# A change to a kernel

A Trainium2 kernel in raw Bass. Each change is traced through the code before it is run; then its result is given, and at the end why.

## The inputs

From the reference program:

~~~python
D_MODEL = 2048
BATCH = 1
SEQ = 128
DEPTH = 2
DEC_BATCH = 1
DEC_SEQ = 512
PAST_LEN = 128
GRID_W = 64
HEAD_DIM = 128
ATT_HEADS = 8
ATT_KV_HEADS = 2
ATT_WIDTH = ATT_HEADS * HEAD_DIM
KV_WIDTH = ATT_KV_HEADS * HEAD_DIM
CONV_WIDTH = D_MODEL // 4
GLA_HEADS = 4
GLA_DK = 64
GLA_DV = 128
GLA_KW = GLA_HEADS * GLA_DK
GLA_VW = GLA_HEADS * GLA_DV
GLA_RANK = 16
GLA_TAU = 16.0
GLA_CHUNK = 64
Q_BLOCK = 128
ROPE_THETA = 10000.0
EPS = 1e-6
MIX_WIDTH = ATT_WIDTH + CONV_WIDTH + GLA_VW
PROJ_SIZES = (ATT_WIDTH, KV_WIDTH, KV_WIDTH, ATT_WIDTH,
              CONV_WIDTH, CONV_WIDTH, CONV_WIDTH, CONV_WIDTH,
              GLA_KW, GLA_KW, GLA_VW, GLA_VW, 2 * GLA_RANK)
SPLIT_POINTS = tuple(int(s) for s in np.cumsum(PROJ_SIZES)[:-1])
IN_WIDTH = sum(PROJ_SIZES)
kernel_name = "hybrid_diffusion_prefix_trunk_step"
_drawn_inputs = setup_inputs
def setup_inputs(seed: int = 0) -> dict:
    key = jax.random.key(seed)
    ks = jax.random.split(key, 20)
    f32 = jnp.float32
    nrm = lambda k, s: jax.random.normal(k, s, f32)
    return {
        "x_prompt": nrm(ks[0], (BATCH, SEQ, D_MODEL)),
        "x_sample": nrm(ks[1], (DEC_BATCH, DEC_SEQ, D_MODEL)),
        "cache_k": nrm(ks[2], (DEC_BATCH, DEPTH, PAST_LEN, ATT_KV_HEADS, HEAD_DIM)),
        "cache_v": nrm(ks[3], (DEC_BATCH, DEPTH, PAST_LEN, ATT_KV_HEADS, HEAD_DIM)),
        "state_gla": 0.5 * nrm(ks[4], (DEC_BATCH, DEPTH, 2, GLA_HEADS, GLA_DK, GLA_DV)),
        "c": nrm(ks[5], (DEC_BATCH, D_MODEL)),
        "c_ctx": nrm(ks[6], (D_MODEL,)),
        "w_mod": 0.5 * nrm(ks[7], (DEPTH, D_MODEL, 3 * D_MODEL)) * D_MODEL ** -0.5,
        "b_mod": 0.01 * nrm(ks[8], (DEPTH, 3 * D_MODEL)),
        "norm_w": 1.0 + 0.02 * nrm(ks[9], (DEPTH, D_MODEL)),
        "w_in": nrm(ks[10], (DEPTH, D_MODEL, IN_WIDTH)) * D_MODEL ** -0.5,
        "q_norm_w": 1.0 + 0.02 * nrm(ks[11], (DEPTH, HEAD_DIM)),
        "k_norm_w": 1.0 + 0.02 * nrm(ks[12], (DEPTH, HEAD_DIM)),
        "conv_w": nrm(ks[13], (DEPTH, 3, CONV_WIDTH)) * 3 ** -0.5,
        "gla_a_up": nrm(ks[14], (DEPTH, 2, GLA_RANK, GLA_KW)) * GLA_RANK ** -0.5,
        "gla_a_bias": 0.1 * nrm(ks[15], (DEPTH, 2, GLA_KW)),
        "gla_norm_w": 1.0 + 0.02 * nrm(ks[16], (DEPTH, GLA_DV)),
        "w_out": nrm(ks[17], (DEPTH, MIX_WIDTH, D_MODEL)) * MIX_WIDTH ** -0.5,
        "final_norm_w": 1.0 + 0.02 * nrm(ks[18], (D_MODEL,)),
    }
def setup_inputs(seed=0):
    import zlib
    import numpy as np
    out = dict(_drawn_inputs(seed))
    spreads = {}
    factors = {'cache_k': 8.0,
     'cache_v': 8.0,
     'state_gla': 8.0,
     'q_norm_w': 8.0,
     'k_norm_w': 8.516,
     'gla_norm_w': 8.0,
     'final_norm_w': 8.019}
    for name, (base, spread) in spreads.items():
        noise = np.random.default_rng([zlib.crc32(name.encode()), seed]).standard_normal(out[name].shape)
        drawn = base * np.exp(spread * noise) if base else spread * noise
        out[name] = __import__('jax').numpy.asarray(drawn.astype(out[name].dtype))
    for name, factor in factors.items():
        out[name] = (out[name] * factor).astype(out[name].dtype)
    return out
~~~

## The kernel

This version passes the check below. Parts that the changes do not touch are left out, as marked.

~~~python
from contextlib import ExitStack
import numpy as np
import concourse.bass as bass
from concourse import mybir
F32 = mybir.dt.float32
F32R = mybir.dt.float32r
ALU = mybir.AluOpType
ACT = mybir.ActivationFunctionType
AX = mybir.AxisListType
P = 128
SEQ, DEC, PAST = 128, 512, 128
TOK = DEC + SEQ
TT = TOK // P
DEPTH = 2
D = 2048
KT = D // P
HD = 128
HEADS, KVH = 8, 2
GROUP = HEADS // KVH
KEYS = DEC + PAST
CH = 64
NCH = TOK // CH
DEC_CH = DEC // CH
GLA_H, DK, DV, RANK = 4, 64, 128, 16
PAIRS = GLA_H // 2
TAU = 16.0
GRID_W = 64
EPS = 1e-6
ATT_W, KV_W, CONV_W, GKW, GVW = HEADS * HD, KVH * HD, D // 4, GLA_H * DK, GLA_H * DV
CONV_T = CONV_W // P
SIZES = [ATT_W, KV_W, KV_W, ATT_W, CONV_W, CONV_W, CONV_W, CONV_W, GKW, GKW, GVW, GVW]
T_AQ, T_AK, T_AV, T_AG, T_CH, T_CB, T_CC, T_CG, T_GQ, T_GK, T_GV, T_GG, T_LR = [
    int(x) // P for x in np.cumsum([0] + SIZES)]
PLAIN = [(T_AQ, (T_AG - T_AQ) // 2, False), (T_CH, (T_CG - T_CH) // 2, False), (T_GQ, (T_GG - T_GQ) // 2, False)]
GATES = [(T_AG, (T_CH - T_AG) // 2, True), (T_CG, (T_GQ - T_CG) // 2, True), (T_GG, (T_LR - T_GG) // 2, True)]
RUNS = PLAIN + GATES
IN_PAIRS = sum(n for _, n, _ in RUNS)
OUT_PAIRS = KT // 2
MOD_T = 3 * KT
MOD_N = 512
MOD_CHUNKS = 3 * D // MOD_N
LR_W = 2 * RANK
R_BMOD, R_NORM, R_Q, R_K = 0, MOD_T, MOD_T + KT, MOD_T + KT + 1
R_CONV = R_K + 1
R_ABIAS = R_CONV + 3 * CONV_T
R_GNORM = R_ABIAS + 2 * PAIRS
ROWS = R_GNORM + 1
HALF = TOK // 2
AT = 512 - HALF
CLAMP = 40.0 * TAU
STATES = DEC_CH + 1 + SEQ // CH + 1
def state_at(z, chunk):
    if chunk < DEC_CH:
        return chunk if z == 0 else DEC_CH - 1 - chunk
    n = chunk - DEC_CH
    return DEC_CH + 1 + (n if z == 0 else SEQ // CH - 1 - n)
STEPS = [(n, DEC_CH - 1 - n) for n in range(DEC_CH - 1)] + [(DEC_CH + n, NCH - 1 - n) for n in range(SEQ // CH)]
NAMES = """rows_in x_in consts_in rows_turned vecs_ready head_ready embed_turned x_taken x_squared
# ... lines 59 to 69 left out
SEED = 1
SEEDED = """wmod_used0 wmod_used1 wmod_used2 wmod_used3 split0 split1 mod_half mod_acc k_normed kv_turned pv_done q_sq q_scaled gated
g_saved x_new0 x_new1 mod_taken taken0 taken1 pt_copied probs_made g_out g_tok g_ovar tile_done0 tile_done1
stored0 stored1 k_stat kv_stored q_rot prob_turned x_high0 x_high1 mod_summed g_state mod_step0 mod_step1""".split()
def backbone(nc, io):
    with ExitStack() as ctx:
        def sb(name, shape, dtype=F32, stack=ctx):
            return stack.enter_context(nc.sbuf_tensor(name, shape, dtype))
        s = {name: ctx.enter_context(nc.semaphore(name)) for name in NAMES}
        proj_dram = nc.dram_tensor("proj_scratch", [T_LR + 1, P, TOK], F32)
        x_dram = nc.dram_tensor("x_scratch", [P, KT, TOK], F32)
        ident = sb("ident", [P, P])
        rotate = sb("rotate", [P, P])
        ones = sb("ones", [P, P])
# ... lines 84 to 87 left out
        cond = sb("cond", [P, KT, 2])
# ... lines 89 to 93 left out
        raw = [sb(f"raw{i}", [P, KT, P]) for i in range(2)]
        high = [sb(f"high{i}", [P, KT, P], F32R) for i in range(2)]
        low = [sb(f"low{i}", [P, KT, P], F32R) for i in range(2)]
# ... lines 97 to 101 left out
            def ps_(name, shape, dtype=F32):
                return sb(name, shape, dtype, proj_space)
# ... lines 104 to 116 left out
            def mx(name, shape, dtype=F32, stack=mixers):
                return sb(name, shape, dtype, stack)
# ... lines 119 to 122 left out
                def at_(name, shape):
                    return mx(name, shape, F32, att)
# ... lines 125 to 140 left out
                def gl(name, shape):
                    return mx(name, shape, F32, gla)
# ... lines 143 to 153 left out
        psP = [ctx.enter_context(nc.psum_tensor(f"psP{i}", [P, 1024], F32)) for i in range(2)]
        psT = ctx.enter_context(nc.psum_tensor("psT", [P, 1024], F32))
        psO = ctx.enter_context(nc.psum_tensor("psO", [P, 1024], F32))
        per_layer = IN_PAIRS + OUT_PAIRS
        block = ctx.enter_context(nc.Block())
        def fence(eng, n):
            eng.drain().then_inc(s["phase_over"], 1)
            eng.wait_ge(s["phase_over"], 4 * n)
        @block.sync
        def _(sp):
# ... lines 164 to 178 left out
                        (R_ABIAS, io["gla_a_bias"][l].rearrange("z (j p) -> (z j) p", p=P)),
                        (R_GNORM, io["gla_norm_w"][l:l + 1])):
                    sp.dma_start(rows[at:at + src.shape[0], :], src).then_inc(s["rows_in"], 16)
            wm = io["w_mod"][0].rearrange("(k p) n -> p k n", p=P)
            with sp.Fori(0, MOD_CHUNKS) as i:
                for q in range(4):
                    sp.wait_ge(s[f"wmod_used{q}"], i + SEED)
                    sp.dma_start(wmod[q][:], wm[:, q * KT // 4:(q + 1) * KT // 4, bass.ds(i * MOD_N, MOD_N)])\
                        .then_inc(s[f"wmod_in{q}"], 16)
            def weights(w, first, pairs, occ):
                with sp.Fori(0, pairs) as i:
                    for slot in range(2):
                        sp.wait_ge(s[f"split{slot}"], occ + i + SEED)
                        sp.dma_start(raw[slot][:], w[:, :, bass.ds((i * 2 + slot) * P + first * P, P)])\
                            .then_inc(s[f"raw_in{slot}"], 16)
                    yield i
            for l in range(DEPTH):
                occ = l * per_layer
                w_in = io["w_in"][l].rearrange("(k p) n -> p k n", p=P)
                sp.wait_ge(s["phase_over"], 4 * (3 * l + 1))
                sp.dma_start(x_dram[:], xf[:]).then_inc(s["x_saved"], 16)
                before = 0
                for run, (first, pairs, _) in enumerate(RUNS):
                    for i in weights(w_in, first, pairs, occ + before):
                        if l + 1 < DEPTH:
                            nxt = io["w_mod"][l + 1].rearrange("(k p) n -> p k n", p=P)
                            for hf, used in enumerate(("mod_half", "mod_acc")):
                                sp.wait_ge(s[used], i + before + l * IN_PAIRS + SEED)
                                sp.dma_start(mraw[hf][:], nxt[:, hf * KT // 2:(hf + 1) * KT // 2,
                                                             bass.ds((i + before) * 2 * P, 2 * P)])\
                                    .then_inc(s[f"mraw_in{hf}"], 16)
                    before += pairs
                sp.wait_ge(s["split0"], occ + IN_PAIRS + SEED)
                sp.dma_start(raw[0][:, :, 0:LR_W], w_in[:, :, T_LR * P:T_LR * P + LR_W]).then_inc(s["lr_in"], 16)
                sp.wait_ge(s["phase_over"], 4 * (3 * l + 2))
                sp.dma_start(cos[:], io["cos"]).then_inc(s["rope_in"], 16)
                sp.dma_start(sin[:], io["sin"]).then_inc(s["rope_in"], 16)
# ... lines 216 to 238 left out
                sp.wait_ge(s["aup_clear"], l + 1)
                sp.dma_start(pair_mask[:], io["pair_mask"]).then_inc(s["mask_in"], 16)
                sp.dma_start(chunk_keep[:], io["chunk_keep"]).then_inc(s["mask_in"], 16)
                with sp.Fori(0, PAIRS) as pr:
                    sp.wait_ge(s["g_saved"], pr * 32 + l * 32 * PAIRS + SEED)
                    sp.dma_start(lr[:], proj_dram[T_LR, 0:LR_W, :]).then_inc(s["gla_in"], 16)
                    for z in range(2):
# ... lines 246 to 251 left out
                    for z in range(2):
                        sp.dma_start(states[:, z, 0, :], io["state_gla"][0, l, z].rearrange("h d v -> (h d) v")
                                     [bass.ds(pr * P, P), :]).then_inc(s["gla_in"], 16)
                w_out = io["w_out"][l].rearrange("(k p) n -> p k n", p=P)
                sp.wait_ge(s["lr_split"], l + 1)
                first_pair = True
                for i in weights(w_out, 0, OUT_PAIRS, occ + IN_PAIRS):
                    if first_pair:
                        sp.wait_ge(s["phase_over"], 4 * (3 * l + 3))
                        first_pair = False
                    for slot in range(2):
                        sp.wait_ge(s[f"x_new{slot}"], i + l * OUT_PAIRS + SEED)
                        sp.dma_start(old[slot], x_dram[:, bass.ds(i * 2 + slot, 1), :].rearrange("p a t -> p (a t)"))\
                            .then_inc(s[f"old_in{slot}"], 16)
            for i in range(TT):
                sp.wait_ge(s["y_taken"], KT)
                dst = io["y_sample"][0, i * P:(i + 1) * P, :] if i < TT - 1 else io["y_prompt"][0]
                sp.dma_start(dst, ytok[:, i, :]).then_inc(s["y_out"], 16)
            sp.wait_ge(s["y_out"], 16 * TT)
        @block.tensor
        def _(pe):
            def spread(out, lhsT, rhs, start=True, stop=True):
                pe.matmul(out[:, 0:512], lhsT, rhs[:, 0:512], start=start, stop=stop)
                return pe.matmul(out[:, 512:TOK], lhsT, rhs[:, 512:TOK], start=start, stop=stop)
# ... lines 276 to 278 left out
            pe.transpose(psO[:, 0:3 * KT], head_rows[:], ident[0:3 * KT, 0:3 * KT]).then_inc(s["rows_turned"], 1)
            pe.transpose(psT[:, 0:ROWS], rows[0:ROWS, :], ident[0:ROWS, 0:ROWS]).then_inc(s["rows_turned"], 1)
            pe.wait_ge(s["x_in"], 16 * TT)
            for k in range(KT):
# ... lines 283 to 287 left out
            for l in range(1, DEPTH):
                pe.wait_ge(s["rows_in"], 16 * (10 + 7 * l))
                pe.wait_ge(s["vecs_ready"], l)
                pe.transpose(psT[:, 0:ROWS], rows[0:ROWS, :], ident[0:ROWS, 0:ROWS]).then_inc(s["rows_turned"], 1)
            pe.wait_ge(s["head_ready"], 1)
            pe.wait_ge(s["vecs_ready"], DEPTH)
            with pe.Fori(0, MOD_CHUNKS // 2) as i:
                for half in range(2):
                    if half == 0:
                        pe.wait_ge(s["mod_taken"], i + SEED)
                    for q in range(4):
                        pe.wait_ge(s[f"wmod_in{q}"], i * 32 + (half * 16 + 16))
# ... lines 300 to 308 left out
                        mm = pe.matmul(psO[:, at:at + 2], mod_rows[half][:, j * P:(j + 1) * P], ident[0:2, 0:2],
                                       start=True, stop=True)
                    mm.then_inc(s["mod_turned"], 1)
            def project(slot):
                out = psP[slot]
                n = 0
                for k in range(KT):
                    for w, x in ((high, x_high), (high, x_low), (low, x_high)):
                        for half in range(2):
                            mm = pe.matmul(out[:, AT + half * HALF:AT + (half + 1) * HALF], w[slot][:, k, :],
                                           x[:, k, half * HALF:(half + 1) * HALF],
                                           start=(n == 0), stop=(n == 3 * KT - 1))
                        n += 1
                return mm
            def pair(i, occ):
                for slot in range(2):
                    pe.wait_ge(s[f"split{slot}"], i + occ + 1 + SEED)
                    pe.wait_ge(s[f"taken{slot}"], i + occ + SEED)
                    project(slot).then_inc(s[f"tile_done{slot}"], 1)
            for l in range(DEPTH):
                occ = l * per_layer
                fence(pe, 3 * l + 1)
                spread(psO, ones[:], sq_sum).then_inc(s["stat_summed"], 1)
                pe.wait_ge(s["x_split"], KT * (l + 1))
                before = 0
                for run, (first, pairs, _) in enumerate(RUNS):
                    with pe.Fori(0, pairs) as i:
                        pair(i, occ + before)
                        if l + 1 < DEPTH:
                            pe.wait_ge(s["mod_acc"], i + before + l * IN_PAIRS + 1 + SEED)
                            pe.wait_ge(s["mod_taken"], i + before + l * IN_PAIRS + MOD_CHUNKS // 2 + SEED)
                            for n in range(2):
                                for v in range(2):
                                    mm = pe.matmul(psT[:, 2 * n + v:2 * n + v + 1], macc[:, v, n * P:(n + 1) * P],
                                                   ones[:, 0:1], start=True, stop=True)
                            mm.then_inc(s["mod_summed"], 1)
                    before += pairs
                pe.wait_ge(s["lr_split"], l + 1)
                pe.wait_ge(s["taken0"], occ + IN_PAIRS + SEED)
                project(0).then_inc(s["lr_done"], 1)
                fence(pe, 3 * l + 2)
                with pe.Fori(0, KVH) as g:
# ... lines 351 to 353 left out
                    pe.wait_ge(s["gated"], hd0 + SEED)
                    spread(psO, ones[:], ksq).then_inc(s["k_stat"], 1)
                    pe.wait_ge(s["k_normed"], kv + 1 + SEED)
                    pe.matmul(psO[:, 0:DEC], rotate[:], kn[:, 0:DEC], start=True, stop=True).then_inc(s["k_rot"], 1)
                    pe.wait_ge(s["v_in"], kv * 16 + 16)
                    pe.wait_ge(s["ck_in"], kv * 16 + 16)
# ... lines 360 to 379 left out
                        def score(i):
                            pe.wait_ge(s["probs_made"], hd * TT + max(i - 1, 0) + SEED)
                            if i < TT - 1:
                                q = qr[:, i * P:(i + 1) * P]
                                pe.matmul(psP[i % 2][:, 0:512], q, keys[:, 0:512], start=True, stop=True)
                                mm = pe.matmul(psP[i % 2][:, 512:KEYS], q, keys[:, 512:KEYS], start=True, stop=True)
                            else:
                                mm = pe.matmul(psP[i % 2][:, 0:SEQ], qw[:, DEC:TOK], keys[:, KEYS:KEYS + SEQ],
                                               start=True, stop=True)
                            mm.then_inc(s["scored"], 1)
                        def turn(i):
                            pe.wait_ge(s["probs_scaled"], hd * TT + i + 1)
                            pe.wait_ge(s["pt_copied"], hd * TT + i + SEED)
                            for j in range(KEYS // P if i < TT - 1 else 1):
                                mm = pe.transpose(psT[:, j * P:(j + 1) * P], probs[i % 2][:, j * P:(j + 1) * P], ident[:])
                            mm.then_inc(s["prob_turned"], 1)
# ... lines 396 to 407 left out
                with pe.Fori(0, PAIRS) as pr:
# ... lines 409 to 461 left out
                    for hh in range(2):
                        pe.wait_ge(s["g_osq"], gp * 2 + hh + 1)
                        pe.wait_ge(s["g_ovar"], gp * 2 + hh + SEED)
                        spread(psO, ones[:], stage[hh]).then_inc(s["g_ostat"], 1)
                fence(pe, 3 * l + 3)
                pe.wait_ge(s["mix_split"], KT * (l + 1))
                with pe.Fori(0, OUT_PAIRS) as i:
                    pair(i, occ + IN_PAIRS)
            fence(pe, 3 * DEPTH + 1)
            spread(psO, ones[:], sq_sum).then_inc(s["stat_summed"], 1)
            for k in range(KT):
                pe.wait_ge(s["y_scaled"], k + 1)
# ... lines 474 to 478 left out
        @block.scalar
        def _(act):
            act.wait_ge(s["rows_turned"], 1)
            act.activation(head[:], psO[:, 0:3 * KT], ACT.Copy).then_inc(s["head_ready"], 1)
# ... lines 483 to 485 left out
            act.wait_ge(s["rows_turned"], 2)
            act.activation(vecs[:, 0, :], psT[:, 0:ROWS], ACT.Copy).then_inc(s["vecs_ready"], 1)
            for k in range(KT):
                act.wait_ge(s["embed_turned"], k + 1)
                act.activation(xf[:, k, :], psP[k % 2][:, 0:TOK], ACT.Copy).then_inc(s["x_taken"], 1)
            for l in range(1, DEPTH):
                act.wait_ge(s["rows_turned"], l + 2)
                act.activation(vecs[:, l, :], psT[:, 0:ROWS], ACT.Copy).then_inc(s["vecs_ready"], 1)
            with act.Fori(0, MOD_CHUNKS // 2) as i:
                for half in range(2):
# ... lines 496 to 501 left out
            def ln_exp(src, tmp, out, ready, n, ln_sem, exp_sem):
                act.wait_ge(s[ready], n + (SEED if ready in SEEDED else 0))
                act.activation(tmp, src, ACT.Ln).then_inc(s[ln_sem], 1)
                act.wait_ge(s[ln_sem], n)
                act.activation(out, tmp, ACT.Exp, scale=-0.5).then_inc(s[exp_sem], 1)
            for l in range(DEPTH):
# ... lines 508 to 572 left out
                        def prob(i):
                            width = KEYS if i < TT - 1 else SEQ
                            act.wait_ge(s["nm_ready"], hd * TT + i + 1)
                            act.wait_ge(s["prob_turned"], hd * TT + max(i - 1, 0) + SEED)
                            act.activation(probs[i % 2][:, 0:width], psP[i % 2][:, 0:width], ACT.Exp,
                                           bias=nm[:, i:i + 1], scale=qs[:, i:i + 1], accum_out=sums[:, i:i + 1])\
                                .then_inc(s["probs_made"], 1)
                        def take(i):
                            act.wait_ge(s["prob_turned"], hd * TT + i + 1 + SEED)
                            if i < TT - 1:
                                act.activation(probs_t[:, :, i * P:(i + 1) * P],
                                               psT[:, 0:KEYS].rearrange("p (a b) -> p a b", b=P), ACT.Copy)\
                                    .then_inc(s["pt_copied"], 1)
                            else:
                                act.activation(probs_p[:], psT[:, 0:P], ACT.Copy).then_inc(s["pt_copied"], 1)
# ... lines 588 to 634 left out
                with act.Fori(0, OUT_PAIRS) as i:
                    for slot in range(2):
                        act.wait_ge(s[f"x_new{slot}"], i + l * OUT_PAIRS + SEED)
                        act.wait_ge(s[f"tile_done{slot}"], i + occ + IN_PAIRS + 1 + SEED)
                        for v, part in ((0, slice(0, DEC)), (1, slice(DEC, TOK))):
                            a = act.activation(stage[slot][:, part], psP[slot][:, AT:AT + TOK][:, part], ACT.Identity,
# ... lines 641 to 650 left out
        def _(dve):
            dve.memset(ones[:], 1.0).then_inc(s["ones_set"], 1)
            for k in range(KT):
                dve.wait_ge(s["x_taken"], k + 1)
# ... lines 655 to 659 left out
                dve.wait_ge(s["x_squared"], 2 * k)
                dve.tensor_tensor(sq_sum[:], sq_sum[:], r_a[:], ALU.add).then_inc(s["x_squared"], 1)
            def refine(out, v, r0, tmp, exp_sem, n, step_sem, base, scale=None):
                dve.wait_ge(s[exp_sem], n)
                dve.scalar_tensor_tensor(tmp, r0, -0.5, r0, ALU.mult, ALU.mult).then_inc(s[step_sem], 1)
                dve.wait_ge(s[step_sem], base + 1)
                dve.tensor_tensor(tmp, tmp, v, ALU.mult).then_inc(s[step_sem], 1)
                dve.wait_ge(s[step_sem], base + 2)
                return dve.scalar_tensor_tensor(out, tmp, 1.5, r0, ALU.add, ALU.mult)
            def split_pair(i, occ):
                for slot in range(2):
                    dve.wait_ge(s[f"raw_in{slot}"], (i + occ) * 16 + 16)
                    dve.wait_ge(s[f"tile_done{slot}"], i + occ + SEED)
                    dve.tensor_copy(high[slot][:], raw[slot][:]).then_inc(s[f"high{slot}"], 1)
                    dve.wait_ge(s[f"high{slot}"], i + occ + 1)
                    dve.tensor_tensor(low[slot][:], raw[slot][:], high[slot][:].bitcast(F32), ALU.subtract)\
                        .then_inc(s[f"split{slot}"], 1)
            for l in range(DEPTH):
                occ = l * per_layer
                fence(dve, 3 * l + 1)
                dve.wait_ge(s["mod_taken"], MOD_CHUNKS // 2 + l * IN_PAIRS + SEED)
                dve.wait_ge(s["vecs_ready"], DEPTH)
                dve.tensor_tensor(mod[:], mod_raw[:, l], vecs[:, l, R_BMOD:R_BMOD + MOD_T].unsqueeze(2)
                                  .to_broadcast([P, MOD_T, 2]), ALU.add).then_inc(s["mod_added"], 1)
                dve.wait_ge(s["mod_added"], l + 1)
                dve.scalar_tensor_tensor(mod_a[:], mod[:, KT:2 * KT, :], 1.0, vecs[:, l, R_NORM:R_NORM + KT].unsqueeze(2)
                                         .to_broadcast([P, KT, 2]), ALU.add, ALU.mult).then_inc(s["mod_ready"], 1)
                dve.wait_ge(s["stat_summed"], l + 1)
                dve.tensor_scalar(r_a[:], psO[:, 0:TOK], 1.0 / D, EPS, ALU.mult, ALU.add).then_inc(s["stat_var"], 1)
                refine(rstd[:], r_a[:], r_b[:], sq_sum[:], "stat_exp", l + 1, "stat_rs", 3 * l)\
                    .then_inc(s["stat_rs"], 1)
                dve.wait_ge(s["stat_rs"], 3 * l + 3)
                with dve.Fori(0, KT // 2) as i:
# ... lines 693 to 697 left out
                    for slot in range(2):
                        dve.wait_ge(s[f"x_high{slot}"], n + 1 + SEED)
                        dve.tensor_tensor(x_low[:, bass.ds(i * 2 + slot, 1), :].rearrange("p a b -> p (a b)"), stage[slot][:],
                                          x_high[:, bass.ds(i * 2 + slot, 1), :].rearrange("p a b -> p (a b)").bitcast(F32),
                                          ALU.subtract).then_inc(s["x_split"], 1)
                before = 0
                for run, (first, pairs, _) in enumerate(RUNS):
                    with dve.Fori(0, pairs) as i:
                        split_pair(i, occ + before)
                        if l + 1 < DEPTH:
                            u = i + (before + l * IN_PAIRS)
                            dve.wait_ge(s["mod_summed"], u + SEED)
                            for n in range(KT):
                                hf, k = n // (KT // 2), n % (KT // 2)
                                if k == 0:
                                    dve.wait_ge(s[f"mraw_in{hf}"], u * 16 + 16)
                                for v in range(2):
                                    c = cond[:, n, v:v + 1]
                                    if n == 0:
                                        m = dve.tensor_scalar(macc[:, v, :], mraw[hf][:, k, :], c, None, ALU.mult)
                                    else:
                                        if v == 0:
                                            dve.wait_ge(s["mod_step0"], u * (KT - 1) + n + SEED)
                                        elif n == KT // 2:
                                            dve.wait_ge(s["mod_half"], u + 1 + SEED)
                                        else:
                                            dve.wait_ge(s["mod_step1"], u * (KT - 2) + (n if n < KT // 2 else n - 1) + SEED)
                                        m = dve.scalar_tensor_tensor(macc[:, v, :], mraw[hf][:, k, :], c,
                                                                     macc[:, v, :], ALU.mult, ALU.add)
                                    if v == 0 and n < KT - 1:
                                        m.then_inc(s["mod_step0"], 1)
                                    elif v == 1 and n == KT // 2 - 1:
                                        m.then_inc(s["mod_half"], 1)
                                    elif v == 1 and n == KT - 1:
                                        m.then_inc(s["mod_acc"], 1)
                                    elif v == 1:
                                        m.then_inc(s["mod_step1"], 1)
                    before += pairs
                dve.wait_ge(s["lr_in"], 16 * (l + 1))
                dve.wait_ge(s["tile_done0"], occ + IN_PAIRS + SEED)
                dve.tensor_copy(high[0][:, :, 0:LR_W], raw[0][:, :, 0:LR_W]).then_inc(s["lr_high"], 1)
                dve.wait_ge(s["lr_high"], l + 1)
                dve.tensor_tensor(low[0][:, :, 0:LR_W], raw[0][:, :, 0:LR_W], high[0][:, :, 0:LR_W].bitcast(F32),
                                  ALU.subtract).then_inc(s["lr_split"], 1)
                fence(dve, 3 * l + 2)
                dve.wait_ge(s["x_saved"], 16 * (l + 1))
                dve.wait_ge(s["rope_in"], 32 * (l + 1))
                with dve.Fori(0, KVH) as g:
                    kv = g + l * KVH
                    hd0 = g * GROUP + l * HEADS
                    dve.wait_ge(s["k_stat"], kv + 1 + SEED)
                    dve.tensor_scalar(r_a[:], psO[:, 0:TOK], 1.0 / HD, EPS, ALU.mult, ALU.add).then_inc(s["k_var"], 1)
                    refine(rstd[:], r_a[:], r_b[:], ksq[:], "k_exp", kv + 1, "k_n", kv * 3).then_inc(s["k_n"], 1)
                    dve.wait_ge(s["k_n"], kv * 3 + 3)
# ... lines 752 to 759 left out
                    dve.wait_ge(s["k_r"], kv * 3 + 3)
                    dve.tensor_tensor(keys[:, 0:DEC], t1[:], t2[:], ALU.add).then_inc(s["k_roped"], 1)
                    with dve.Fori(0, GROUP) as h:
                        hd = h + hd0
                        dve.wait_ge(s["q_in"], hd * 16 + 16)
                        dve.tensor_scalar(qw[:], qraw[:], vecs[:, l, R_Q:R_Q + 1], None, ALU.mult).then_inc(s["q_scaled"], 1)
                        dve.wait_ge(s["q_rot"], hd + 1 + SEED)
                        dve.tensor_tensor(t2[:], psO[:, 0:DEC], sin[:], ALU.mult).then_inc(s["q_r"], 1)
# ... lines 768 to 774 left out
                        dve.wait_ge(s["q_n"], hd * 3 + 3)
                        dve.tensor_scalar(qs[:], inv[:], HD ** -0.5, None, ALU.mult).then_inc(s["q_rs"], 1)
                        dve.wait_ge(s["q_rs"], hd + 1)
                        def row_max(i):
                            width = KEYS if i < TT - 1 else SEQ
                            dve.wait_ge(s["scored"], hd * TT + i + 1)
                            dve.tensor_reduce(mx_[:, i:i + 1], psP[i % 2][:, 0:width], AX.X, ALU.max)\
                                .then_inc(s["max_step"], 1)
                            dve.wait_ge(s["max_step"], hd * TT + i + 1)
                            dve.tensor_scalar(nm[:, i:i + 1], mx_[:, i:i + 1], qs[:, i:i + 1], -1.0, ALU.mult, ALU.mult)\
                                .then_inc(s["nm_ready"], 1)
                        def scale_probs(i):
                            width = KEYS if i < TT - 1 else SEQ
                            dve.wait_ge(s["probs_made"], hd * TT + i + 1 + SEED)
                            dve.reciprocal(inv[:, i:i + 1], sums[:, i:i + 1]).then_inc(s["inv_ready"], 1)
                            dve.wait_ge(s["inv_ready"], hd * TT + i + 1)
                            dve.tensor_scalar(probs[i % 2][:, 0:width], probs[i % 2][:, 0:width], inv[:, i:i + 1], None,
                                              ALU.mult).then_inc(s["probs_scaled"], 1)
# ... lines 793 to 801 left out
                dve.wait_ge(s["gated"], (l + 1) * HEADS + SEED)
                dve.wait_ge(s["kv_stored"], 32 * KVH * (l + 1) + SEED)
                dve.memset(aup[:], 0.0).then_inc(s["aup_clear"], 1)
                dve.wait_ge(s["mask_in"], 32 * (l + 1))
                with dve.Fori(0, PAIRS) as pr:
                    gp = pr + l * PAIRS
                    dve.wait_ge(s["g_z"], gp * 2 + 2)
                    dve.tensor_scalar(gm[:], gz[:], 0.0, None, ALU.min).then_inc(s["g_min"], 1)
                    dve.wait_ge(s["g_min"], gp + 1)
                    dve.scalar_tensor_tensor(gz[:].rearrange("p a b -> p (a b)"), gm[:].rearrange("p a b -> p (a b)"), 2.0,
                                             gz[:].rearrange("p a b -> p (a b)"), ALU.mult, ALU.subtract)\
                        .then_inc(s["g_neg"], 1)
                    dve.wait_ge(s["g_ln"], gp + 1)
                    dve.tensor_tensor(gm[:], gm[:], gz[:], ALU.subtract).then_inc(s["g_lf"], 1)
                    dve.wait_ge(s["g_lf"], gp + 1)
                    dve.tensor_tensor_scan(cum[:, 0, :], chunk_keep[:], gm[:, 0, :], 0.0, ALU.mult, ALU.add)\
# ... lines 818 to 872 left out
                    for hh in range(2):
                        n = gp * 2 + hh
                        dve.wait_ge(s["g_ostat"], n + 1)
                        dve.tensor_scalar(r_a[:], psO[:, 0:TOK], 1.0 / DV, EPS, ALU.mult, ALU.add).then_inc(s["g_ovar"], 1)
                        refine(rstd[:], r_a[:], r_b[:], sq_sum[:], "g_oexp", n + 1, "g_on", n * 3).then_inc(s["g_on"], 1)
                        dve.wait_ge(s["g_on"], n * 3 + 3)
# ... lines 879 to 884 left out
                with dve.Fori(0, KT) as k:
                    dve.wait_ge(s["mix_high"], k + l * KT + 1)
                    dve.tensor_tensor(x_low[:, bass.ds(k, 1), :], xf[:, bass.ds(k, 1), :],
                                      x_high[:, bass.ds(k, 1), :].bitcast(F32), ALU.subtract).then_inc(s["mix_split"], 1)
                dve.wait_ge(s["lr_done"], l + 1)
                with dve.Fori(0, OUT_PAIRS) as i:
                    split_pair(i, occ + IN_PAIRS)
            fence(dve, 3 * DEPTH + 1)
            dve.wait_ge(s["stat_summed"], DEPTH + 1)
            dve.tensor_scalar(r_a[:], psO[:, 0:TOK], 1.0 / D, EPS, ALU.mult, ALU.add).then_inc(s["stat_var"], 1)
            refine(rstd[:], r_a[:], r_b[:], sq_sum[:], "stat_exp", DEPTH + 1, "stat_rs", 3 * DEPTH).then_inc(s["stat_rs"], 1)
            dve.wait_ge(s["stat_rs"], 3 * DEPTH + 3)
            for k in range(KT):
                dve.scalar_tensor_tensor(xf[:, k, :], xf[:, k, :], head[:, 2 * KT + k:2 * KT + k + 1], rstd[:],
                                         ALU.mult, ALU.mult).then_inc(s["y_scaled"], 1)
        @block.gpsimd
        def _(pool):
            for name in SEEDED:
                pool.sem_inc(s[name], SEED)
# ... lines 904 to 951 left out
_INS = ["x_prompt", "x_sample", "cache_k", "cache_v", "state_gla", "c", "c_ctx", "w_mod", "b_mod", "norm_w", "w_in",
        "q_norm_w", "k_norm_w", "conv_w", "gla_a_up", "gla_a_bias", "gla_norm_w", "w_out", "final_norm_w"]
_OUTS = {"y_prompt": (1, SEQ, D), "y_sample": (1, DEC, D), "new_k": (1, DEPTH, SEQ, KVH, HD),
# ... lines 955 to 978 left out
def kernel(**inputs):
# ... lines 980 to 982 left out
    arrays, io = {}, {}
    given = {name: np.ascontiguousarray(inputs[name]) for name in _INS}
    given.update(tables())
    for name, a in given.items():
        arrays[f"in_{name}_dram"] = a
        io[name] = nc.dram_tensor(f"in_{name}_dram", a.shape, mybir.dt.from_np(a.dtype), kind="ExternalInput").ap()
    for name, shape in _OUTS.items():
        io[name] = nc.dram_tensor(f"out_{name}_dram", shape, F32, kind="ExternalOutput").ap()
# ... lines 991 to 994 left out
~~~

## The check

Each version is built for the chip and then run in the instruction-level simulator with its race detector on. The run must end, and the outputs must be finite and agree with the reference within bounds. A version can fail by a data race, a semaphore race, a deadlock, NaN or inf, wrong values, a read of memory that it has not written, or a refusal by the build. The simulator fills memory that was never written with NaN and refuses most reads of bytes that still belong to an earlier tile.

## Change 1, to the kernel above

~~~diff
--- before.py
+++ after.py
@@ -179,34 +179,39 @@
                         (R_ABIAS, io["gla_a_bias"][l].rearrange("z (j p) -> (z j) p", p=P)),
                         (R_GNORM, io["gla_norm_w"][l:l + 1])):
                     sp.dma_start(rows[at:at + src.shape[0], :], src).then_inc(s["rows_in"], 16)
+            def weight_pair(w, first, i, occ):
+                for slot in range(2):
+                    sp.wait_ge(s[f"split{slot}"], occ + i + SEED)
+                    sp.dma_start(raw[slot][:], w[:, :, bass.ds((i * 2 + slot) * P + first * P, P)])\
+                        .then_inc(s[f"raw_in{slot}"], 16)
+            weight_pair(io["w_in"][0].rearrange("(k p) n -> p k n", p=P), 0, 0, 0)
             wm = io["w_mod"][0].rearrange("(k p) n -> p k n", p=P)
             with sp.Fori(0, MOD_CHUNKS) as i:
                 for q in range(4):
                     sp.wait_ge(s[f"wmod_used{q}"], i + SEED)
                     sp.dma_start(wmod[q][:], wm[:, q * KT // 4:(q + 1) * KT // 4, bass.ds(i * MOD_N, MOD_N)])\
                         .then_inc(s[f"wmod_in{q}"], 16)
-            def weights(w, first, pairs, occ):
-                with sp.Fori(0, pairs) as i:
-                    for slot in range(2):
-                        sp.wait_ge(s[f"split{slot}"], occ + i + SEED)
-                        sp.dma_start(raw[slot][:], w[:, :, bass.ds((i * 2 + slot) * P + first * P, P)])\
-                            .then_inc(s[f"raw_in{slot}"], 16)
-                    yield i
+            def mod_weights(l, u):
+                nxt = io["w_mod"][l + 1].rearrange("(k p) n -> p k n", p=P)
+                for hf, used in enumerate(("mod_half", "mod_acc")):
+                    sp.wait_ge(s[used], u + l * IN_PAIRS + SEED)
+                    sp.dma_start(mraw[hf][:], nxt[:, hf * KT // 2:(hf + 1) * KT // 2, bass.ds(u * 2 * P, 2 * P)])\
+                        .then_inc(s[f"mraw_in{hf}"], 16)
             for l in range(DEPTH):
                 occ = l * per_layer
                 w_in = io["w_in"][l].rearrange("(k p) n -> p k n", p=P)
+                if l > 0:
+                    weight_pair(w_in, 0, 0, occ)
                 sp.wait_ge(s["phase_over"], 4 * (3 * l + 1))
                 sp.dma_start(x_dram[:], xf[:]).then_inc(s["x_saved"], 16)
+                if l + 1 < DEPTH:
+                    mod_weights(l, 0)
                 before = 0
                 for run, (first, pairs, _) in enumerate(RUNS):
-                    for i in weights(w_in, first, pairs, occ + before):
+                    with sp.Fori(int(run == 0), pairs) as i:
+                        weight_pair(w_in, first, i, occ + before)
                         if l + 1 < DEPTH:
-                            nxt = io["w_mod"][l + 1].rearrange("(k p) n -> p k n", p=P)
-                            for hf, used in enumerate(("mod_half", "mod_acc")):
-                                sp.wait_ge(s[used], i + before + l * IN_PAIRS + SEED)
-                                sp.dma_start(mraw[hf][:], nxt[:, hf * KT // 2:(hf + 1) * KT // 2,
-                                                             bass.ds((i + before) * 2 * P, 2 * P)])\
-                                    .then_inc(s[f"mraw_in{hf}"], 16)
+                            mod_weights(l, i + before)
                     before += pairs
                 sp.wait_ge(s["split0"], occ + IN_PAIRS + SEED)
                 sp.dma_start(raw[0][:, :, 0:LR_W], w_in[:, :, T_LR * P:T_LR * P + LR_W]).then_inc(s["lr_in"], 16)
@@ -254,15 +259,17 @@
                                      [bass.ds(pr * P, P), :]).then_inc(s["gla_in"], 16)
                 w_out = io["w_out"][l].rearrange("(k p) n -> p k n", p=P)
                 sp.wait_ge(s["lr_split"], l + 1)
-                first_pair = True
-                for i in weights(w_out, 0, OUT_PAIRS, occ + IN_PAIRS):
-                    if first_pair:
-                        sp.wait_ge(s["phase_over"], 4 * (3 * l + 3))
-                        first_pair = False
+                def old_pair(i):
                     for slot in range(2):
                         sp.wait_ge(s[f"x_new{slot}"], i + l * OUT_PAIRS + SEED)
                         sp.dma_start(old[slot], x_dram[:, bass.ds(i * 2 + slot, 1), :].rearrange("p a t -> p (a t)"))\
                             .then_inc(s[f"old_in{slot}"], 16)
+                weight_pair(w_out, 0, 0, occ + IN_PAIRS)
+                sp.wait_ge(s["phase_over"], 4 * (3 * l + 3))
+                old_pair(0)
+                with sp.Fori(1, OUT_PAIRS) as i:
+                    weight_pair(w_out, 0, i, occ + IN_PAIRS)
+                    old_pair(i)
             for i in range(TT):
                 sp.wait_ge(s["y_taken"], KT)
                 dst = io["y_sample"][0, i * P:(i + 1) * P, :] if i < TT - 1 else io["y_prompt"][0]
@@ -309,10 +316,12 @@
                         mm = pe.matmul(psO[:, at:at + 2], mod_rows[half][:, j * P:(j + 1) * P], ident[0:2, 0:2],
                                        start=True, stop=True)
                     mm.then_inc(s["mod_turned"], 1)
-            def project(slot):
+            def project(slot, operand=None, done=0):
                 out = psP[slot]
                 n = 0
                 for k in range(KT):
+                    if operand and k % 2 == 0:
+                        pe.wait_ge(s[operand], done + k + 2)
                     for w, x in ((high, x_high), (high, x_low), (low, x_high)):
                         for half in range(2):
                             mm = pe.matmul(out[:, AT + half * HALF:AT + (half + 1) * HALF], w[slot][:, k, :],
@@ -320,28 +329,32 @@
                                            start=(n == 0), stop=(n == 3 * KT - 1))
                         n += 1
                 return mm
-            def pair(i, occ):
+            def pair(i, occ, operand=None, done=0):
                 for slot in range(2):
                     pe.wait_ge(s[f"split{slot}"], i + occ + 1 + SEED)
                     pe.wait_ge(s[f"taken{slot}"], i + occ + SEED)
-                    project(slot).then_inc(s[f"tile_done{slot}"], 1)
+                    project(slot, operand if slot == 0 else None, done).then_inc(s[f"tile_done{slot}"], 1)
+            def mod_sums(l, u):
+                pe.wait_ge(s["mod_acc"], u + l * IN_PAIRS + 1 + SEED)
+                pe.wait_ge(s["mod_taken"], u + l * IN_PAIRS + MOD_CHUNKS // 2 + SEED)
+                for n in range(2):
+                    for v in range(2):
+                        mm = pe.matmul(psT[:, 2 * n + v:2 * n + v + 1], macc[:, v, n * P:(n + 1) * P],
+                                       ones[:, 0:1], start=True, stop=True)
+                mm.then_inc(s["mod_summed"], 1)
             for l in range(DEPTH):
                 occ = l * per_layer
                 fence(pe, 3 * l + 1)
                 spread(psO, ones[:], sq_sum).then_inc(s["stat_summed"], 1)
-                pe.wait_ge(s["x_split"], KT * (l + 1))
+                pair(0, occ, "x_split", KT * l)
+                if l + 1 < DEPTH:
+                    mod_sums(l, 0)
                 before = 0
                 for run, (first, pairs, _) in enumerate(RUNS):
-                    with pe.Fori(0, pairs) as i:
+                    with pe.Fori(int(run == 0), pairs) as i:
                         pair(i, occ + before)
                         if l + 1 < DEPTH:
-                            pe.wait_ge(s["mod_acc"], i + before + l * IN_PAIRS + 1 + SEED)
-                            pe.wait_ge(s["mod_taken"], i + before + l * IN_PAIRS + MOD_CHUNKS // 2 + SEED)
-                            for n in range(2):
-                                for v in range(2):
-                                    mm = pe.matmul(psT[:, 2 * n + v:2 * n + v + 1], macc[:, v, n * P:(n + 1) * P],
-                                                   ones[:, 0:1], start=True, stop=True)
-                            mm.then_inc(s["mod_summed"], 1)
+                            mod_sums(l, i + before)
                     before += pairs
                 pe.wait_ge(s["lr_split"], l + 1)
                 pe.wait_ge(s["taken0"], occ + IN_PAIRS + SEED)
@@ -464,8 +477,8 @@
                         pe.wait_ge(s["g_ovar"], gp * 2 + hh + SEED)
                         spread(psO, ones[:], stage[hh]).then_inc(s["g_ostat"], 1)
                 fence(pe, 3 * l + 3)
-                pe.wait_ge(s["mix_split"], KT * (l + 1))
-                with pe.Fori(0, OUT_PAIRS) as i:
+                pair(0, occ + IN_PAIRS, "mix_split", KT * l)
+                with pe.Fori(1, OUT_PAIRS) as i:
                     pair(i, occ + IN_PAIRS)
             fence(pe, 3 * DEPTH + 1)
             spread(psO, ones[:], sq_sum).then_inc(s["stat_summed"], 1)
@@ -666,16 +679,43 @@
                 dve.tensor_tensor(tmp, tmp, v, ALU.mult).then_inc(s[step_sem], 1)
                 dve.wait_ge(s[step_sem], base + 2)
                 return dve.scalar_tensor_tensor(out, tmp, 1.5, r0, ALU.add, ALU.mult)
-            def split_pair(i, occ):
-                for slot in range(2):
-                    dve.wait_ge(s[f"raw_in{slot}"], (i + occ) * 16 + 16)
-                    dve.wait_ge(s[f"tile_done{slot}"], i + occ + SEED)
-                    dve.tensor_copy(high[slot][:], raw[slot][:]).then_inc(s[f"high{slot}"], 1)
-                    dve.wait_ge(s[f"high{slot}"], i + occ + 1)
-                    dve.tensor_tensor(low[slot][:], raw[slot][:], high[slot][:].bitcast(F32), ALU.subtract)\
-                        .then_inc(s[f"split{slot}"], 1)
+            def split(slot, i, occ):
+                dve.wait_ge(s[f"raw_in{slot}"], (i + occ) * 16 + 16)
+                dve.wait_ge(s[f"tile_done{slot}"], i + occ + SEED)
+                dve.tensor_copy(high[slot][:], raw[slot][:]).then_inc(s[f"high{slot}"], 1)
+                dve.wait_ge(s[f"high{slot}"], i + occ + 1)
+                dve.tensor_tensor(low[slot][:], raw[slot][:], high[slot][:].bitcast(F32), ALU.subtract)\
+                    .then_inc(s[f"split{slot}"], 1)
+            def mod_tiles(u):
+                dve.wait_ge(s["mod_summed"], u + SEED)
+                for n in range(KT):
+                    hf, k = n // (KT // 2), n % (KT // 2)
+                    if k == 0:
+                        dve.wait_ge(s[f"mraw_in{hf}"], u * 16 + 16)
+                    for v in range(2):
+                        c = cond[:, n, v:v + 1]
+                        if n == 0:
+                            m = dve.tensor_scalar(macc[:, v, :], mraw[hf][:, k, :], c, None, ALU.mult)
+                        else:
+                            if v == 0:
+                                dve.wait_ge(s["mod_step0"], u * (KT - 1) + n + SEED)
+                            elif n == KT // 2:
+                                dve.wait_ge(s["mod_half"], u + 1 + SEED)
+                            else:
+                                dve.wait_ge(s["mod_step1"], u * (KT - 2) + (n if n < KT // 2 else n - 1) + SEED)
+                            m = dve.scalar_tensor_tensor(macc[:, v, :], mraw[hf][:, k, :], c,
+                                                         macc[:, v, :], ALU.mult, ALU.add)
+                        if v == 0 and n < KT - 1:
+                            m.then_inc(s["mod_step0"], 1)
+                        elif v == 1 and n == KT // 2 - 1:
+                            m.then_inc(s["mod_half"], 1)
+                        elif v == 1 and n == KT - 1:
+                            m.then_inc(s["mod_acc"], 1)
+                        elif v == 1:
+                            m.then_inc(s["mod_step1"], 1)
             for l in range(DEPTH):
                 occ = l * per_layer
+                split(0, 0, occ)
                 fence(dve, 3 * l + 1)
                 dve.wait_ge(s["mod_taken"], MOD_CHUNKS // 2 + l * IN_PAIRS + SEED)
                 dve.wait_ge(s["vecs_ready"], DEPTH)
@@ -700,38 +740,16 @@
                         dve.tensor_tensor(x_low[:, bass.ds(i * 2 + slot, 1), :].rearrange("p a b -> p (a b)"), stage[slot][:],
                                           x_high[:, bass.ds(i * 2 + slot, 1), :].rearrange("p a b -> p (a b)").bitcast(F32),
                                           ALU.subtract).then_inc(s["x_split"], 1)
+                split(1, 0, occ)
+                if l + 1 < DEPTH:
+                    mod_tiles(l * IN_PAIRS)
                 before = 0
                 for run, (first, pairs, _) in enumerate(RUNS):
-                    with dve.Fori(0, pairs) as i:
-                        split_pair(i, occ + before)
+                    with dve.Fori(int(run == 0), pairs) as i:
+                        for slot in range(2):
+                            split(slot, i, occ + before)
                         if l + 1 < DEPTH:
-                            u = i + (before + l * IN_PAIRS)
-                            dve.wait_ge(s["mod_summed"], u + SEED)
-                            for n in range(KT):
-                                hf, k = n // (KT // 2), n % (KT // 2)
-                                if k == 0:
-                                    dve.wait_ge(s[f"mraw_in{hf}"], u * 16 + 16)
-                                for v in range(2):
-                                    c = cond[:, n, v:v + 1]
-                                    if n == 0:
-                                        m = dve.tensor_scalar(macc[:, v, :], mraw[hf][:, k, :], c, None, ALU.mult)
-                                    else:
-                                        if v == 0:
-                                            dve.wait_ge(s["mod_step0"], u * (KT - 1) + n + SEED)
-                                        elif n == KT // 2:
-                                            dve.wait_ge(s["mod_half"], u + 1 + SEED)
-                                        else:
-                                            dve.wait_ge(s["mod_step1"], u * (KT - 2) + (n if n < KT // 2 else n - 1) + SEED)
-                                        m = dve.scalar_tensor_tensor(macc[:, v, :], mraw[hf][:, k, :], c,
-                                                                     macc[:, v, :], ALU.mult, ALU.add)
-                                    if v == 0 and n < KT - 1:
-                                        m.then_inc(s["mod_step0"], 1)
-                                    elif v == 1 and n == KT // 2 - 1:
-                                        m.then_inc(s["mod_half"], 1)
-                                    elif v == 1 and n == KT - 1:
-                                        m.then_inc(s["mod_acc"], 1)
-                                    elif v == 1:
-                                        m.then_inc(s["mod_step1"], 1)
+                            mod_tiles(i + (before + l * IN_PAIRS))
                     before += pairs
                 dve.wait_ge(s["lr_in"], 16 * (l + 1))
                 dve.wait_ge(s["tile_done0"], occ + IN_PAIRS + SEED)
@@ -802,6 +820,9 @@
                 dve.wait_ge(s["gated"], (l + 1) * HEADS + SEED)
                 dve.wait_ge(s["kv_stored"], 32 * KVH * (l + 1) + SEED)
                 dve.memset(aup[:], 0.0).then_inc(s["aup_clear"], 1)
+                dve.wait_ge(s["lr_done"], l + 1)
+                for slot in range(2):
+                    split(slot, 0, occ + IN_PAIRS)
                 dve.wait_ge(s["mask_in"], 32 * (l + 1))
                 with dve.Fori(0, PAIRS) as pr:
                     gp = pr + l * PAIRS
@@ -886,9 +907,9 @@
                     dve.wait_ge(s["mix_high"], k + l * KT + 1)
                     dve.tensor_tensor(x_low[:, bass.ds(k, 1), :], xf[:, bass.ds(k, 1), :],
                                       x_high[:, bass.ds(k, 1), :].bitcast(F32), ALU.subtract).then_inc(s["mix_split"], 1)
-                dve.wait_ge(s["lr_done"], l + 1)
-                with dve.Fori(0, OUT_PAIRS) as i:
-                    split_pair(i, occ + IN_PAIRS)
+                with dve.Fori(1, OUT_PAIRS) as i:
+                    for slot in range(2):
+                        split(slot, i, occ + IN_PAIRS)
             fence(dve, 3 * DEPTH + 1)
             dve.wait_ge(s["stat_summed"], DEPTH + 1)
             dve.tensor_scalar(r_a[:], psO[:, 0:TOK], 1.0 / D, EPS, ALU.mult, ALU.add).then_inc(s["stat_var"], 1)
~~~

### Trace

1. The hunks in order.
- sync, head: `weights` becomes `weight_pair`. The first `w_in` pair of layer 0 goes to `raw[0..1]` before the `wmod` loop. `mod_weights(l, u)` fills `mraw` under `mod_half`/`mod_acc`.
- sync, layer start: for l > 0 the first pair loads before `phase_over`, and `mod_weights(l, 0)` follows `x_saved`. The loops start at `int(run == 0)`.
- sync, w_out: `old_pair(i)` is a function. Pair 0 is loaded, then `phase_over` 4(3l+3) is awaited, then `old_pair(0)`, then `Fori(1, OUT_PAIRS)`.
- tensor: `project` takes `operand`/`done` and waits every second k. Pair 0 is peeled in both projections, and `mod_sums` becomes a function.
- vector: `split` and `mod_tiles` become functions. `split(0, 0, occ)` precedes the first fence of a layer and `split(1, 0, occ)` follows the x split.
- vector, GLA start: after `aup_clear` it waits `lr_done`, then runs `split(slot, 0, occ + IN_PAIRS)` for both slots, before `mask_in` and the `PAIRS` loop.
- vector, out projection: the loop starts at 1 and the `lr_done` wait is gone from there.

2. Constants. PLAIN pairs are 6, 6, 4 and GATES pairs are 4, 2, 2, so IN_PAIRS = 24. OUT_PAIRS = 8 and `per_layer` = 32. Run 0 has 6 pairs, so `Fori(1, 6)` plus the peeled pair gives 6, and `T_AQ` = 0 matches `first` = 0 in the peeled call.

3. Layer 0 start. Does the early load find its semaphore? `split0` must reach 0 + SEED = 1, which `pool.sem_inc` gives. `raw_in0` rises to 16. Vector `split(0, 0, 0)` waits `raw_in0` >= 16 and `tile_done0` >= 1 (seeded), then writes `high[0]` and `low[0]`. These three are allocated on `ctx`, not in `proj_space` or `mixers`, so stack reuse cannot place another tensor there. Lines 97 to 116 are left out, so an explicit view of them cannot be excluded. `wmod` loads do not depend on vector's split, and the fence is reached.

4. Layer 1 start. Sync waits `split0` >= 32 + 1, met by the 32nd split of layer 0. Vector waits `raw_in0` >= 33*16 = 528 and `tile_done0` >= 33, the 32nd projection. Tensor issues that before its fence, so in itself this placement makes no cycle.

5. Partial waits in `project`. At k = 0 the wait is `x_split` >= KT*l + 2, and at k = 14 it is KT*l + 16. Vector increments `x_split` in tile order, each after waiting on `x_high{slot}`, so tile k's high and low parts are both written when the count reaches k + 1. Slot 1 has no such wait but runs on the same queue after the k = 14 wait has passed. `mix_split` has the same form with k increments per layer of 16. Closed.

6. Does tensor write `psP[0]` while something reads it? The fence in front of the peeled pair, and `taken0` >= occ + SEED from pair to pair, guard it, and the statistics sit in `psO`, which is separate banks. The printed x-split lines read `stage` and `x_high`, not `psP`. Lines 693 to 697 are left out.

7. `mod_tiles` and `mod_sums`. u = 0 comes from the peeled call and 1 to 23 from loops. `mraw_in` waits are u*16 + 16, matched one for one by `mod_weights(0, u)`. Vector runs `split(1, 0, 0)` before `mod_tiles(0)`, and tensor needs `split1` before `mod_sums`. Sync issues `mod_weights(0, 0)` before pair 1, whose `split0` wait is 2. No cycle.

8. The w_out split moved into the GLA phase. Vector in layer 0 reaches `dve.wait_ge(s["lr_done"], 1)`, satisfied before fence 3l+2 by tensor. Next is `split(0, 0, 24)`, which waits `raw_in0` >= 24*16 + 16 = 400. So far `raw_in0` holds 24 loads, 384; the low-rank load raises `lr_in`, not `raw_in0`. The 25th load must come from `weight_pair(w_out, 0, 0, occ + IN_PAIRS)`.

9. Where is that load in sync's program? After `aup_clear` and the two `mask_in` loads comes `with sp.Fori(0, PAIRS) as pr:`, and only after this loop the `lr_split` wait and the `weight_pair` call. The loop opens with `sp.wait_ge(s["g_saved"], pr * 32 + l * 32 * PAIRS + SEED)`.
- pr = 0: needs 1, the seed; it passes, and the loads of pair 0 are issued.
- pr = 1: needs 33, two completed 16-increments belonging to pair 0.

10. Can `g_saved` reach 33 while vector stands at its `raw_in0` wait? The incrementing lines are left out. The wait stands before the reload of single-buffered `lr` and `states[:, z, 0, :]`, so it marks pair 0 as finished and saved. Pair 0 needs vector: `g_min`, `g_neg`, `g_lf`, the scan into `cum`, and the `g_ovar`/`g_on` normalisation are all in vector's `Fori(0, PAIRS)`, which follows the new split. Tensor's statistic for hh = 1 waits `g_ovar` >= gp*2 + 1 + SEED, which vector's hh = 0 step must raise. A save that follows the pair's output cannot happen first.

11. The cycle: vector waits for the w_out load in `raw_in0`; sync, in front of that load, waits for `g_saved` of pair 0; pair 0 waits for vector. Before the change vector split w_out after the GLA phase, so sync had already left its loop; the early split in vector has no matching early load in sync. Sync executes its own stream in order, and no other printed line loads `raw[0]` for this count.

12. Remaining place: dropping the later `lr_done` wait is covered by the earlier one on the same engine, and `old_pair(0)` stays behind `phase_over`. These are sound.

13. Weighing: a hidden alias of `high`/`low` is only possible, while the cycle holds on every schedule in layer 0 as long as `g_saved` follows vector's GLA work. The forecast is a run that stops in the first GLA phase, with vector at `raw_in0` >= 400 and sync at `g_saved` >= 33.

Verdict before the run: it deadlocks (chance of passing: 4 in 100).

### Result

The version deadlocked.

~~~text
DeadlockException: Deadlock detected!
simulate(): machine quiescent with 13 timeline(s) still parked — deadlock:
  Core 0: SP waits for ACT, ACT waits for DVE, DVE waits for SP.
  The program has branches, so an instruction said to be still to come may never run.
  Core 0: SP is stuck at I-477 (DMACopy, kernel.py:249): g_saved (Sem246) is 1 and must be >= 33. ACT I-6624 (DMACopy, kernel.py:640) would add 16, but comes 23 instructions after I-6587, where ACT is stuck; 3 more instructions would add to it.
  Core 0: ACT is stuck at I-6587 (Activation, kernel.py:621): g_neg (Sem218) is 0 and must be >= 1. DVE I-8639 (TensorScalarPtr, kernel.py:832
~~~

## Trying a fix

Step 11 found this cycle. The message has SP at `g_saved` 1, needing 33, and ACT at `g_neg` 0, needing 1; DVE's wait is cut off, likely `raw_in0` >= 400. The first `w_out` load must precede sync's `PAIRS` loop, keeping vector's early split.

~~~diff
--- before.py
+++ after.py
@@ -245,4 +245,7 @@
                 sp.dma_start(pair_mask[:], io["pair_mask"]).then_inc(s["mask_in"], 16)
                 sp.dma_start(chunk_keep[:], io["chunk_keep"]).then_inc(s["mask_in"], 16)
+                w_out = io["w_out"][l].rearrange("(k p) n -> p k n", p=P)
+                sp.wait_ge(s["lr_split"], l + 1)
+                weight_pair(w_out, 0, 0, occ + IN_PAIRS)
                 with sp.Fori(0, PAIRS) as pr:
                     sp.wait_ge(s["g_saved"], pr * 32 + l * 32 * PAIRS + SEED)
@@ -258,6 +261,4 @@
                         sp.dma_start(states[:, z, 0, :], io["state_gla"][0, l, z].rearrange("h d v -> (h d) v")
                                      [bass.ds(pr * P, P), :]).then_inc(s["gla_in"], 16)
-                w_out = io["w_out"][l].rearrange("(k p) n -> p k n", p=P)
-                sp.wait_ge(s["lr_split"], l + 1)
                 def old_pair(i):
                     for slot in range(2):
@@ -265,5 +266,4 @@
                         sp.dma_start(old[slot], x_dram[:, bass.ds(i * 2 + slot, 1), :].rearrange("p a t -> p (a t)"))\
                             .then_inc(s[f"old_in{slot}"], 16)
-                weight_pair(w_out, 0, 0, occ + IN_PAIRS)
                 sp.wait_ge(s["phase_over"], 4 * (3 * l + 3))
                 old_pair(0)
~~~

The load now needs only `lr_split` and `split0`/`split1` at occ + 24 + SEED, all reached before the GLA phase, so `raw_in0` gets to 400 and vector goes on. The load count and the order on `raw` stay as they were. What remains is a left-out view that places GLA data in `raw`, `high` or `low`, or a race at layer 1's early split. Both look less likely than a pass. Chance of passing: 80 in 100.

The patched version passed the check.

The run confirms that sync now passes the GLA phase and that keeping vector's early split is sound in the simulator; the patched version was not run on a chip. The patch cures the fault and gives up no part of the change. "The load now needs only `lr_split` and `split0`/`split1`" names the load's own waits; sync must first also pass `sp.wait_ge(s["aup_clear"], l + 1)`, which vector raises before its split.

## Why change 1 failed

The rule that decides the case comes from the code and the message: each engine waits in its own program order, so a load cannot meet a wait on which the loop in front of it depends. Before the change vector split w_out behind its GLA loop, where sync had already left its own. A chip would hang too (not run); the Trainium skill's "Debugging Trainium Hangs" lists unsatisfiable semaphore waits as a cause.

The trace in hindsight. The forecast of a deadlock was right, and steps 8 to 11 decided it.

Step 10 rested on left-out lines when it placed the save after the pair's vector work. The message settles this: the `g_saved` copy comes behind ACT's wait on `g_neg`. Step 10's reading of sync's wait as a guard on `lr` and `states` was also inferred. The doubt in steps 3 and 13 about a hidden alias of `high` and `low` did not trouble the patched version, which keeps the early splits and passed.

To carry over. When a consumer's wait moves ahead of a loop on one engine, find the load that meets it in the issuing engine's program, and check that no wait in front of that load needs work the consumer does only after the moved wait.
